# A change to a kernel

A Trainium2 kernel in raw Bass. Each change is traced through the code before it is run; then its result is given, and at the end why.

## The inputs

From the reference program:

~~~python
D_MODEL = 1024
BATCH = 1
SEQ = 1024
DEPTH = 2
DEC_BATCH = 8
DEC_SEQ = 1
PAST_LEN = 8192
PAGE_SIZE = 128
D_MIX = D_MODEL
S5_WIDTH = D_MIX // 4
S5_GROUP = 16
S5_GROUPS = S5_WIDTH // S5_GROUP
S5_STATE = 64
S5_DT_MIN = 1e-3
S5_DT_MAX = 1e-1
MLA_HEADS = 8
MLA_NOPE = 64
MLA_ROPE = 32
MLA_V = 64
MLA_WIDTH = MLA_HEADS * MLA_V
MLA_Q_LORA = D_MODEL // 4
MLA_KV_LORA = D_MODEL // 8
MLA_SCALE = (MLA_NOPE + MLA_ROPE) ** -0.5
ROPE_THETA = 10000.0
GLA_HEADS = 4
GLA_WIDTH = D_MIX - S5_WIDTH - MLA_WIDTH
GLA_DV = GLA_WIDTH // GLA_HEADS
GLA_DK = GLA_DV // 2
GLA_GATE_RANK = 16
GLA_GATE_NORM = 16.0
GLA_CHUNK = 64
D_FF = 11 * D_MODEL // 4
CONV_W = 3
QBLOCK = 128
RMS_EPS = 1e-6
NEG_INF = -1e30
IN_SPLITS = (S5_WIDTH, MLA_Q_LORA, MLA_KV_LORA, MLA_ROPE, GLA_HEADS * GLA_DK, GLA_HEADS * GLA_DK, GLA_WIDTH, GLA_GATE_RANK, GLA_WIDTH)
D_IN = sum(IN_SPLITS)
kernel_name = 'hymba_style_s5_mla_gla_convglu_step'
~~~

The reference program's inputs, by name, type and shape:

~~~text
x_prompt: float32 [1, 1024, 1024]
x_sample: float32 [8, 1, 1024]
cache_mla_ckv: float32 [2, 640, 128, 128]
cache_mla_krope: float32 [2, 640, 128, 32]
page_table: int32 [8, 64]
state_s5: float32 [2, 8, 16, 64, 2]
state_gla: float32 [2, 8, 4, 32, 64]
state_ffn_conv: float32 [2, 8, 2, 2816]
norm_mix_g: float32 [2, 1024]
w_in: float32 [2, 1024, 1456]
s5_a_re: float32 [2, 16, 64]
s5_a_im: float32 [2, 16, 64]
s5_log_dt: float32 [2, 16]
s5_b_re: float32 [2, 16, 64, 16]
s5_b_im: float32 [2, 16, 64, 16]
s5_c_re: float32 [2, 16, 16, 64]
s5_c_im: float32 [2, 16, 16, 64]
s5_d: float32 [2, 256]
s5_w_glu: float32 [2, 256, 256]
s5_b_glu: float32 [2, 256]
mla_q_norm_g: float32 [2, 256]
mla_w_qb: float32 [2, 256, 768]
mla_kv_norm_g: float32 [2, 128]
mla_w_uk: float32 [2, 128, 8, 64]
mla_w_uv: float32 [2, 128, 8, 64]
gla_w_gate: float32 [2, 16, 128]
gla_b_gate: float32 [2, 128]
gla_norm_g: float32 [2, 256]
w_out: float32 [2, 1024, 1024]
norm_ffn_g: float32 [2, 1024]
w_ffn_in: float32 [2, 1024, 5632]
ffn_conv_w: float32 [2, 3, 2816]
ffn_conv_b: float32 [2, 2816]
w_ffn_out: float32 [2, 2816, 1024]
norm_final_g: float32 [1024]
~~~

## The kernel

This version passes the check below. Parts that the changes do not touch are left out, as marked.

~~~python
import math
import concourse.bass as bass
from concourse import mybir
F32 = mybir.dt.float32
F32R = mybir.dt.float32r
I32 = mybir.dt.int32
U32 = mybir.dt.uint32
ALU = mybir.AluOpType
ACT = mybir.ActivationFunctionType
AX = mybir.AxisListType.X
P = 128
D_MODEL = 1024
SEQ = 1024
DEPTH = 2
SAMPLES = 8
PAST_LEN = 8192
PAGE = 128
TOKENS = SEQ + SAMPLES
NSPLIT = 3
NCOL = TOKENS // NSPLIT
KT = D_MODEL // P
S5_GROUPS, S5_CH, S5_STATE = 16, 16, 64
S5_STEP = 8
S5_CHUNKS = SEQ // S5_STEP
S5_LOG, S5_LEVELS = 3, 7
HEADS, NOPE, ROPE, V_DIM, LATENT, Q_LORA = 8, 64, 32, 64, 128, 256
MLA_SCALE = (NOPE + ROPE) ** -0.5
GLA_HEADS, GLA_DK, GLA_DV, GLA_RANK, GLA_CHUNK = 4, 32, 64, 16, 64
# ... lines 29 to 31 left out
EPS = 1e-6
NEG = -1e30
QT = SEQ // P
# ... lines 35 to 52 left out
class Steps:
    def __init__(self, eng, sem, base=0):
        self.eng, self.sem, self.base, self.n = eng, sem, base, 0
    def link(self, ins):
        self.n += 1
        ins.then_inc(self.sem, 1)
        self.eng.wait_ge(self.sem, self.base + self.n)
V_MIX, V_FFN, V_FIN, V_CW, V_CB, V_D, V_BGLU, V_QN, V_KVN, V_BG, V_GN = 0, 8, 16, 24, 90, 112, 114, 116, 118, 119, 120
def n3(t):
    return t.rearrange("p (n j) -> p n j", n=NSPLIT)
class Trunk:
    def __init__(self, nc, I, O, scratch):
        self.nc, self.I, self.O, self.scratch = nc, I, O, scratch
# ... lines 66 to 69 left out
        self.hc = sb("hc", [P, KT, TOKENS])
        self.big = sb("big", [P, FT * TOKENS])
        self.wring = sb("wring", [P, 3 * D_FF])
        at = lambda name, shape, word, dt=F32R: nc.alloc_sbuf_tensor_at(name, shape, dt, offset=base + 4 * word)
# ... lines 74 to 101 left out
        self.ps = nc.alloc_psum_tensor("ps", [P, 8, 512], F32)
    def sb(self, name, shape, dt=F32):
        return self.nc.alloc_sbuf_tensor(name, shape, dt)
    def sem(self, name):
        s = self.nc.alloc_semaphore(name)
        self.sems.append(s)
        return s
# ... lines 109 to 112 left out
    def C(self, name, w=None):
        a, n = CONST_AT[name]
        return self.cst[:, a:a + (w or n)]
    def T(self, i, n=1):
        return self.big[:, i * TOKENS:(i + n) * TOKENS]
    def W(self, a, n):
        return self.wring[:, a:a + n]
    def V(self, c, n=1):
        return self.vec[:, c:c + n]
    def psn(self, b):
        return self.ps[:, b:b + NSPLIT, 0:NCOL]
    def product(self, pe, bank, pairs, ready=None):
        last = None
        for k, (lhsT, rhs) in enumerate(pairs):
            if ready:
                ready(k)
            for n in range(NSPLIT):
                last = pe.matmul(self.ps[0:lhsT.shape[1], bank + n, 0:NCOL], lhsT, rhs[:, n * NCOL:(n + 1) * NCOL],
                                 start=(k == 0), stop=(k == len(pairs) - 1))
        return last
    def split_product(self, pe, bank, terms, ready=None):
        last = None
# ... lines 135 to 142 left out
    def of_layer(self, name):
# ... lines 144 to 146 left out
    def setup(self):
        nc, I, ps, xT, hc, big, vec, cst, idx_f = self.nc, self.I, self.ps, self.xT, self.hc, self.big, self.vec, self.cst, self.idx_f
        ident = self.C("ident", P)
# ... lines 150 to 167 left out
            def _(sp):
                sp.dma_start(cst[:, :], I["consts"]).then_inc(z_const, 16)
                x = I["x_prompt"].rearrange("b (t p) d -> p (b t) d", p=P)
                sp.dma_start(xrow[:, 0:4], x[:, 0:4]).then_inc(z_x[0], 16)
                sp.dma_start(xsrow, I["x_sample"].rearrange("b s d -> (b s) d")).then_inc(z_x[1], 16)
                sp.dma_start(table, I["page_table"].rearrange("b n -> (b n)").partition_broadcast(P)).then_inc(z_load, 16)
                sp.dma_start(xrow[:, 4:8], x[:, 4:8]).then_inc(z_x[1], 16)
                sp.dma_start(vec[:, V_FIN:V_FIN + KT], I["norm_final_g"].rearrange("(k p) -> p k", p=P)).then_inc(z_load, 16)
                sp.wait_ge(z_load, 32)
# ... lines 177 to 253 left out
    def project(self):
        nc, ps, xT, hc, rstd, wring, s5par = self.nc, self.ps, self.xT, self.hc, self.rstd, self.wring, self.s5par
        L, T, V, C = self.of_layer, self.T, self.V, self.C
# ... lines 257 to 291 left out
        ones, ident = C("ones"), C("ident", P)
# ... lines 293 to 298 left out
        big = self.big
# ... lines 300 to 310 left out
        with nc.Block() as block:
            @block.gpsimd
            def _(pool):
                rows = L("s5_a_re").rearrange("g p -> p g"), L("s5_a_im").rearrange("g p -> p g")
# ... lines 315 to 338 left out
            def _(sp):
                sp.dma_start(V(V_MIX, KT), L("norm_mix_g").rearrange("(k p) -> p k", p=P)).then_inc(a_vec, 16)
                sp.dma_start(self.wg[:, :], L("gla_w_gate")).then_inc(a_gate, 16)
                for m, (_, parts) in enumerate(tiles):
                    before = [j for j in range(m) if home[j] == home[m]]
                    if before:
                        sp.wait_ge(a_mm, before[-1] + 1)
                    if home[m] == 2:
                        sp.wait_ge(a_prep, 1)
                    for src, n, at in parts:
                        sp.dma_start(slot(m, "raw")[:, :, at:at + n], w_in[:, :, src:src + n]).then_inc(a_w[home[m]], 16)
                sp.wait_ge(a_gate, 16)
# ... lines 351 to 411 left out
            def _(dve):
                s = Steps(dve, a_dve)
                TT, TS, STT = dve.tensor_tensor, dve.tensor_scalar, dve.scalar_tensor_tensor
# ... lines 415 to 551 left out
                    elif m + 2 < len(tiles):
                        low_weights(m + 2)
    def gla_homes(self):
# ... lines 555 to 561 stand in the diff
        b_u = self.sem("b_u")
        b_ud = self.sem("b_ud")
# ... lines 564 to 576 left out
        b_hs = self.sem("b_hs")
# ... lines 578 to 582 left out
        b_yt = self.sem("b_yt")
        b_du = self.sem("b_du")
        b_ge = self.sem("b_ge")
        b_g = self.sem("b_g")
        b_sg = self.sem("b_sg")
# ... lines 588 to 591 left out
        b_ga = self.sem("b_ga")
        b_pre = self.sem("b_pre")
# ... lines 594 to 599 stand in the diff
        XW = YW + SAMPLES
        Z, G = self.Z, self.G
# ... lines 602 to 608 stand in the diff
        uP = W(2048, 2 * TOKENS).rearrange("p (m n) -> p m n", m=2)
        misc = W(2048 + 32 * HW, 8448 - 2048 - 32 * HW)
        hraw, h0, h0s, vs, hs, h1 = (misc[:, i * P:(i + 1) * P] for i in (0, 3, 4, 5, 6, 7))
        hd = misc[:, P:3 * P].rearrange("p (o q) -> p o q", o=2)
        hrow = misc[:, 8 * P:10 * P].rearrange("p (o q) -> p o q", o=2)
# ... lines 614 to 620 stand in the diff
        su, sy = self.scratch["s5_u"], self.scratch["s5_y"]
        turn_c, turn_s = (hc[:, m:m + 2, :].rearrange("p m n -> p (m n)")[:, 0:16 * S5_CHUNKS] for m in (0, 6))
        decay = big[:, R1:R1 + 16 * S5_CHUNKS]
        work = hc[:, 2:5, :].rearrange("p m n -> p (m n)")
        half1, half2 = work[:, 0:1024], work[:, 1024:2048]
# ... lines 626 to 631 stand in the diff
            @block.sync
            def _(sp):
                sp.dma_start(wglu, L("s5_w_glu").rearrange("(k p) c -> p k c", p=P)).then_inc(b_in, 16)
                sp.dma_start(hraw, L("state_s5").rearrange("b g p r -> (b g) (p r)")).then_inc(b_in, 16)
# ... lines 636 to 640 left out
                for s in range(S5_STEP):
# ... lines 642 to 647 left out
                for t in range(S5_STEP):
                    dst = sy[:, t, :].rearrange("(g c) k -> c g k", g=16)
                    sp.dma_start(dst, Y[16 * t:16 * t + 16, :, :]).then_inc(b_yd, 16)
                sp.wait_ge(b_yd, 16 * S5_STEP)
                for m in range(2):
# ... lines 653 to 668 stand in the diff
                    last = pe.matmul(ps[:, 0, g * 16:g * 16 + 16], Z[:, g].rearrange("p i c -> p (i c)"), self.ck[:, g, :],
                                     start=True, stop=True)
                last.then_inc(b_k, 1)
                for q in range(4):
                    for g in range(4 * q, 4 * q + 4):
                        last = pe.transpose(ps[:, 1 + q, (g % 4) * P:(g % 4 + 1) * P], Z[:, g].rearrange("p i c -> p (i c)"), ident)
                    last.then_inc(b_k, 1)
                pe.wait_ge(b_ke, 1)
                for t in range(S5_STEP):
# ... lines 678 to 690 left out
                self.product(pe, 5, [(self.wg[:, :], T(8)[0:GLA_RANK, :])]).then_inc(b_z, 1)
# ... lines 692 to 727 left out
                pe.wait_ge(b_hs, 1)
                pe.transpose(ps[:, 6, 0:P], hs, ident)
                pe.transpose(ps[0:16, 6, P:2 * P], h1[:, 0:16], ident).then_inc(b_ht, 1)
# ... lines 731 to 737 left out
                for m in range(2):
                    last = pe.transpose(ps[0:8, 7, m * P:(m + 1) * P], T(4 + m)[:, SEQ:TOKENS], ident)
                last.then_inc(b_gt, 1)
                pe.wait_ge(b_zs, 1)
                pe.wait_ge(b_gte, 2)
                for bank in range(2):
                    pe.matmul(ps[:, bank, :], W(1024, P), C("chunk_reset")[:, 0:512], start=True, stop=True)
                pe.wait_ge(b_pre, 4)
                pe.wait_ge(b_ye, 6)
                for q in range(2):
# ... lines 748 to 758 stand in the diff
                    act.activation(uP[:, m, 0:SEQ].rearrange("p (s k) -> p s k", s=S5_STEP),
                                   T(m)[:, 0:SEQ].rearrange("p (k s) -> p s k", s=S5_STEP), ACT.Copy).then_inc(b_u, 1)
# ... lines 761 to 776 left out
                act.activation(n3(gate), self.psn(5), ACT.Identity, bias=V(V_BG)).then_inc(b_gz, 1)
# ... lines 778 to 784 left out
                act.activation(soft, gate, ACT.Abs).then_inc(b_ga, 1)
                act.wait_ge(b_ga, 1)
# ... lines 787 to 792 stand in the diff
                    act.activation(Y[:, 3 * i:3 * i + n, :].rearrange("p g k -> p (g k)"), ps[:, i, 0:n * YW], ACT.Copy).then_inc(b_ye, 1)
                act.wait_ge(b_ht, 1)
# ... lines 795 to 798 left out
                for q in range(4):
                    act.wait_ge(b_gt, q + 1)
                    act.activation(vt[:, 2 * q:2 * q + 2, :].rearrange("p t c -> p (t c)"), ps[:, q, :], ACT.Copy).then_inc(b_gte, 1)
                act.wait_ge(b_gt, 5)
                act.activation(vt[0:8, 8, :], ps[0:8, 7, 0:256], ACT.Copy).then_inc(b_gte, 1)
                act.wait_ge(b_pre, 1)
                act.activation(E, b, ACT.Exp).then_inc(b_ga, 1)
                act.wait_ge(b_pre, 2)
                act.activation(kl, kl, ACT.Exp).then_inc(b_ga, 1)
                act.activation(ke, b, ACT.Exp, scale=-1.0).then_inc(b_ga, 1)
# ... lines 809 to 821 stand in the diff
                STT, TT = dve.scalar_tensor_tensor, dve.tensor_tensor
                cs = [t.rearrange("p (g k) -> p g k", g=16) for t in (turn_c, turn_s)]
# ... lines 824 to 872 left out
                TT(hs.rearrange("p (b g) -> p g b", g=16), gb(h0), gb(vs), ALU.add).then_inc(b_hs, 1)
                dve.wait_ge(b_ga, 3)
                s.link(dve.tensor_scalar(gate, gate, 0.0, 1.0 / GLA_NORM, ALU.min, ALU.mult))
                s.link(STT(gate, soft, -1.0 / GLA_NORM, gate, ALU.mult, ALU.add))
                dve.tensor_tensor_scan(b, C("chunk_reset"), gate, 0.0, ALU.mult, ALU.add).then_inc(b_pre, 1)
                dve.wait_ge(b_pre, 1)
                dve.wait_ge(b_y, 6)
                ch = lambda t: t[:, 0:SEQ].rearrange("p (c i) -> p c i", i=GLA_CHUNK)
                dve.memset(kl[:, SEQ:TOKENS], 0.0)
                TT(ch(kl), ch(b)[:, :, 63:64].to_broadcast([P, 16, 64]), ch(b), ALU.subtract).then_inc(b_pre, 1)
                dve.wait_ge(b_ga, 4)
                STT(qe, T(2), GLA_DK ** -0.5, E, ALU.mult, ALU.mult).then_inc(b_pre, 1)
                dve.wait_ge(b_ga, 5)
# ... lines 886 to 1053 stand in the diff
                        dve.wait_ge(c_o, n - 1)
                    TT(attm[n % 2], ps[:, 2:6, 0:P], gmask.unsqueeze(1).to_broadcast([P, 4, P]),
                       ALU.mult).then_inc(c_attm, 1)
                    dve.wait_ge(c_prod, n + 1)
                    for z in range(2):
                        c = 2 * n + z
                        end = c * GLA_CHUNK + GLA_CHUNK - 1
                        STT(S[(c + 1) % RING], S[c % RING], E[:, end:end + 1], ps[:, z, 256 * (n % 2):256 * (n % 2) + 256],
                            ALU.mult, ALU.add).then_inc(c_st, 1)
                        dve.wait_ge(c_st, c + 2)
                def variance(n):
                    w = P if n < NB else SAMPLES
                    sn = st[0:w, 4 * (n % 2):4 * (n % 2) + 4]
# ... lines 1067 to 1084 stand in the diff
                                   ALU.mult, ALU.mult)
                    last.then_inc(c_fin, 1)
                front(0)
                for n in range(NB):
# ... lines 1089 to 1103 stand in the diff
        ident, ones, swap, causal = C("ident", P), C("ones"), C("rope_swap"), C("causal")
        d_tab = self.sem("d_tab")
        d_sq = self.sem("d_sq")
# ... lines 1107 to 1139 left out
        at = [1344]
        def take(n):
            at[0] += n
            return W(at[0] - n, n)
# ... lines 1144 to 1149 left out
        st = W(256, 16)
        self.qs = qs = W(1024, 64).rearrange("p (b h) -> p b h", b=8)
        self.qr = qr = W(1088, 64).rearrange("p (b h) -> p b h", b=8)
        self.ckv_s, self.kpe_s, self.ct_s = W(1184, 8), self.wring[0:ROPE, 1192:1200], self.wring[0:8, 1200:1328]
        vt = big[:, 5 * TOKENS:5 * TOKENS + QT * 512].rearrange("p (t c) -> p t c", t=QT)
# ... lines 1155 to 1194 left out
        with nc.Block() as block:
# ... lines 1196 to 1224 left out
            def _(pool):
                pool.wait_ge(d_n, 2)
                for pair in keys:
                    for k in pair:
                        pool.tensor_copy(k[NOPE:KQ, 0:SEQ], T(4)[NOPE:KQ, 0:SEQ]).then_inc(d_kp, 1)
                pool.wait_ge(d_kp, 4)
                pool.tensor_copy(self.idx_i[:, :, :], self.idx_f[:, :, :]).then_inc(e_idx, 1)
                pool.wait_ge(e_idx, 1)
                pool.wait_ge(e_s, (PAIRS - 1) * NV)
                for i in range(4):
                    at = bass.IndirectOffsetOnAxis(self.idx_i[:, 0, i:i + 1].bitcast(U32), 0)
                    pool.indirect_dma_start(self.first_rope[:, i, :], None, self.rope_rows, at).then_inc(self.first_r, 16)
                for i in range(4):
                    at = bass.IndirectOffsetOnAxis(self.idx_i[:, LAPS, i:i + 1].bitcast(U32), 0)
                    pool.indirect_dma_start(self.first_keys[i], None, self.ckv_rows, at).then_inc(self.first_k, 16)
# ... lines 1240 to 1359 left out
            def _(act):
# ... lines 1361 to 1403 left out
                def output(u):
# ... lines 1405 to 1407 left out
                    act.activation(otok[p % 2][:, q, z * V_DIM:(z + 1) * V_DIM], ps[:, 6, 0:V_DIM], ACT.Copy,
                                   scale=st[:, 4 + u % 2:5 + u % 2]).then_inc(e_oe, 1)
# ... lines 1410 to 1433 left out
            def _(dve):
                TT, TS, STT = dve.tensor_tensor, dve.tensor_scalar, dve.scalar_tensor_tensor
# ... lines 1436 to 1467 left out
                def rotated(p, z):
                    rows = slice(ROPE * z, ROPE * z + ROPE)
# ... lines 1470 to 1520 left out
    def mla_sample(self):
        nc, ps, hc, big = self.nc, self.ps, self.hc, self.big
        L, T, V, C, W = self.of_layer, self.T, self.V, self.C, self.W
        ident = C("ident", P)
# ... lines 1525 to 1545 left out
        at = {"big": 0, "wring": 1344}
        def take(n, where="wring"):
            a = at[where]
            at[where] = a + n
            assert at[where] <= {"big": FT * TOKENS, "wring": 3 * D_FF}[where]
            return (big if where == "big" else self.wring)[:, a:a + n]
# ... lines 1552 to 1573 left out
        st = take(32)
# ... lines 1575 to 1583 left out
        S_BANK, V_BANK, RING = 3, (5, 6), ((0, 1), (2, 7))
# ... lines 1585 to 1608 left out
        with nc.Block() as block:
            @block.sync
            def _(sp):
                sp.dma_start(wuv, L("mla_w_uv").rearrange("l h n -> l (h n)")).then_inc(f_wuv, 16)
                sp.wait_ge(f_s, 2 * GR - 1)
                for m in range(2):
                    sp.dma_start(self.out_raw(m).rearrange("p (k c) -> p k c", k=KT), w_out[:, :, m * P:(m + 1) * P]).then_inc(self.first_w, 16)
                    if m == 0:
                        sp.wait_ge(self.first_w, 16)
                sp.wait_ge(f_wuv, 16)
# ... lines 1619 to 1772 left out
            def _(dve):
# ... lines 1774 to 1848 left out
                for z in range(2):
                    rows = slice(64 * z, 64 * z + 64)
                    dve.tensor_copy(hc[rows, 2:6, SEQ:TOKENS], v[rows, :, z, :])
    def out_raw(self, m):
        at = (2, 3, 4, 5, 0, 1, 6, 7)[m] * D_MODEL
        return self.stream_raw[:, :, :].rearrange("p k n -> p (k n)")[:, at:at + D_MODEL]
    def out_and_ffn(self):
        nc, ps, xT, hc, rstd = self.nc, self.ps, self.xT, self.hc, self.rstd
        L, V, C, vec = self.of_layer, self.V, self.C, self.vec
        ident, ones = C("ident", P), C("ones")
# ... lines 1859 to 1915 left out
        LINKS = 5
# ... lines 1917 to 1933 left out
        with nc.Block() as block:
# ... lines 1935 to 1965 left out
            def _(pool):
                pool.wait_ge(o_sum, KT - 2)
                for x in g:
                    last = pool.memset(x[:, 0:2], 0.0)
                last.then_inc(g_ce, 1)
# ... lines 1971 to 2123 left out
            def _(dve):
                TT, TS, STT = dve.tensor_tensor, dve.tensor_scalar, dve.scalar_tensor_tensor
# ... lines 2126 to 2165 left out
                def up(i, parity):
                    for t in range(2):
                        f = 2 * i + t
                        last = last_pair(i) and t == 1
                        st = Steps(dve, g_dve, f * LINKS)
# ... lines 2171 to 2214 left out
    def final(self):
        nc, ps, xT, hc, big, rstd = self.nc, self.ps, self.xT, self.hc, self.big, self.rstd
        C, V = self.C, self.V
        ident, ones = C("ident", P), C("ones")
# ... lines 2219 to 2227 left out
        RING = 3
        order = {}
        with nc.Block() as block:
# ... lines 2231 to 2258 left out
            def _(act):
                act.activation(square, xT[:, KT - 1, :], ACT.Square).then_inc(h_sq, 1)
                act.activation(self.small[:, 16:17], ones[:, 0:1], ACT.Sqrt)
                for k in range(2):
                    act.activation(hc[:, k, :], xT[:, k, :], ACT.Copy, scale=V(V_FIN + k)).then_inc(h_ga, 1)
                act.wait_ge(h_var, 2)
                for r in roots:
                    last = act.activation(r, r, ACT.Sqrt)
                last.then_inc(h_sd, 1)
                act.wait_ge(h_r, 2)
                for t, w in tiles:
                    act.wait_ge(h_tr, order[t, 0])
                    dst = y[:, t, 0:HALF] if t < QT else ysm[:, 0:HALF]
                    act.activation(dst, ps[0:w, t % RING, :], ACT.Copy, scale=root[0:w, t:t + 1]).then_inc(h_ea, 1)
            @block.vector
            def _(dve):
                for k in range(2, 4):
                    dve.tensor_scalar(hc[:, k, :], xT[:, k, :], V(V_FIN + k), None, ALU.mult).then_inc(h_gd, 1)
                dve.wait_ge(h_ss, 1)
                for r, x in zip(roots, (ps[:, 7, 0:QT], ps[0:SAMPLES, 7, QT:QT + 1])):
                    dve.tensor_scalar(r, x, 1.0 / D_MODEL, EPS, ALU.mult, ALU.add).then_inc(h_var, 1)
                dve.wait_ge(h_sd, 1)
                for r in roots:
                    dve.reciprocal(r, r).then_inc(h_r, 1)
                dve.wait_ge(h_r, 2)
                dve.wait_ge(h_g, 16)
                for t, w in tiles:
                    dve.wait_ge(h_tr, order[t, 1])
                    dst = y[:, t, HALF:] if t < QT else ysm[:, HALF:]
                    dve.scalar_tensor_tensor(dst, ps[0:w, RING + t % RING, :], root[0:w, t:t + 1], g_row[0:w, :],
                                             ALU.mult, ALU.mult).then_inc(h_ed, 1)
            @block.sync
            def _(sp):
                sp.dma_start(g_row, self.I["norm_final_g"][HALF:D_MODEL].partition_broadcast(P)).then_inc(h_g, 16)
                to = self.O["y_prompt"].rearrange("b (t p) d -> t p (b d)", p=P)
                for t, w in tiles:
                    sp.wait_ge(h_ea, t + 1)
                    sp.wait_ge(h_ed, t + 1)
                    if t < QT:
                        sp.dma_start(to[t], y[:, t, :]).then_inc(h_out, 16)
                    else:
                        sp.dma_start(self.O["y_sample"].rearrange("b s d -> (b s) d"), ysm).then_inc(h_out, 16)
                sp.wait_ge(h_out, 16 * (QT + 1))
OUTPUTS = {
    "y_prompt": (1, SEQ, D_MODEL), "y_sample": (SAMPLES, 1, D_MODEL),
    "new_ckv_prompt": (DEPTH, 1, QT, PAGE, LATENT), "new_krope_prompt": (DEPTH, 1, QT, PAGE, ROPE),
    "new_s5_prompt": (DEPTH, 1, S5_GROUPS, S5_STATE, 2), "new_gla_prompt": (DEPTH, 1, GLA_HEADS, GLA_DK, GLA_DV),
    "new_conv_prompt": (DEPTH, 1, 2, D_FF), "new_ckv_sample": (DEPTH, SAMPLES, 1, LATENT),
    "new_krope_sample": (DEPTH, SAMPLES, 1, ROPE), "new_s5_sample": (DEPTH, SAMPLES, S5_GROUPS, S5_STATE, 2),
    "new_gla_sample": (DEPTH, SAMPLES, GLA_HEADS, GLA_DK, GLA_DV), "new_conv_sample": (DEPTH, SAMPLES, 2, D_FF),
}
def trunk(nc, I, O, scratch):
    t = Trunk(nc, I, O, scratch)
    t.setup()
# ... lines 2313 to 2319 stand in the diff
def shape_constants():
    import numpy as np
    c = {n: np.zeros((P, w), np.float32) for n, w in CONSTS}
    r = np.arange(P)
    c["ident"][r, r] = 1
# ... lines 2325 to 2327 left out
    c["gla_mask"][:] = (r[:, None] <= r[None, :]) & (r[:, None] // GLA_CHUNK == r[None, :] // GLA_CHUNK)
    c["head_block"][:] = r[:, None] // GLA_DK == np.arange(GLA_HEADS * GLA_DV)[None, :] // GLA_DV
# ... lines 2330 to 2343 left out
def kernel(**inputs):
# ... lines 2345 to 2350 left out
    I = {n: nc.dram_tensor(f"in_{n}", a.shape, mybir.dt.from_np(a.dtype), kind="ExternalInput").ap() for n, a in arrays.items()}
    O = {n: nc.dram_tensor(f"out_{n}", s, F32, kind="ExternalOutput").ap() for n, s in OUTPUTS.items()}
    scratch = {"s5_u": nc.dram_tensor("scratch_u", (2 * P, TOKENS), F32, kind="Internal").ap(),
               "s5_y": nc.dram_tensor("scratch_y", (2 * P, S5_STEP, SAMPLES + S5_CHUNKS), F32, kind="Internal").ap(),
               "gla_v": nc.dram_tensor("scratch_v", (SAMPLES, GLA_HEADS * GLA_DV), F32, kind="Internal").ap()}
# ... lines 2356 to 2359 left out
~~~

## The check

Each version is built for the chip and then run in the instruction-level simulator with its race detector on. The run must end, and the outputs must be finite and agree with the reference within bounds. A version can fail by a data race, a semaphore race, a deadlock, NaN or inf, wrong values, a read of memory that it has not written, or a refusal by the build. The simulator fills memory that was never written with NaN and refuses most reads of bytes that still belong to an earlier tile.

## Change 1, to the kernel above

~~~diff
--- before.py
+++ after.py
@@ -555,7 +555,7 @@
         vt = self.big[:, 18 * TOKENS:18 * TOKENS + 9 * 256].rearrange("p (t c) -> p t c", t=9)
         klt = self.big[:, 18 * TOKENS + 9 * 256:18 * TOKENS + 9 * 256 + SEQ].rearrange("p (t c) -> p t c", t=QT)
         return self.T(13), self.T(14), self.T(15), self.T(16), self.T(17), vt, klt
-    def s5(self):
+    def s5_gla(self):
         nc, ps, hc, big = self.nc, self.ps, self.hc, self.big
         L, T, V, C, W, par = self.of_layer, self.T, self.V, self.C, self.W, self.par
         ident, half_swap = C("ident", P), C("half_swap")
@@ -594,6 +594,26 @@
         b_gt = self.sem("b_gt")
         b_gte = self.sem("b_gte")
         b_zs = self.sem("b_zs")
+        c_in = self.sem("c_in")
+        c_silu = self.sem("c_silu")
+        c_dve = self.sem("c_dve")
+        c_zero = self.sem("c_zero")
+        c_prod = self.sem("c_prod")
+        c_oc = self.sem("c_oc")
+        c_att = self.sem("c_att")
+        c_attm = self.sem("c_attm")
+        c_st = self.sem("c_st")
+        c_o = self.sem("c_o")
+        c_var = self.sem("c_var")
+        c_sd = self.sem("c_sd")
+        c_on = self.sem("c_on")
+        c_ot = self.sem("c_ot")
+        c_fin = self.sem("c_fin")
+        c_vs = self.sem("c_vs")
+        c_vb = self.sem("c_vb")
+        c_sn = self.sem("c_sn")
+        c_sb = self.sem("c_sb")
+        c_out = self.sem("c_out")
         R1 = 13 * TOKENS
         HW = SAMPLES + 1 + S5_CHUNKS
         YW = SAMPLES + S5_CHUNKS
@@ -602,7 +622,6 @@
         X = big[:, R1 + 4112:R1 + 4112 + 16 * XW].rearrange("p (g k) -> p g k", g=16)
         W1T = big[:, R1 + 6416:R1 + 6416 + 2048].rearrange("p (g q) -> p g q", g=16)
         wglu = big[:, R1 + 8736:R1 + 9248].rearrange("p (k c) -> p k c", k=2)
-        sgm = W(2048, 2 * TOKENS)
         Tm = W(0, 2048).rearrange("p (g t c) -> p g t c", g=16, t=S5_STEP)
         v = W(2048, 16 * S5_CHUNKS).rearrange("p (g k) -> p g k", g=16)
         H = W(2048 + 16 * HW, 16 * HW).rearrange("p (g k) -> p g k", g=16)
@@ -614,7 +633,7 @@
         gb = lambda t: t.rearrange("p (g b) -> p g b", g=16)
         Y = hc[:, 2:5, :].rearrange("p m n -> p (m n)")[:, 0:16 * YW].rearrange("p (g k) -> p g k", g=16)
         kst = hc[:, 5, 0:256]
-        yT = hc[:, 6:8, :]
+        yT, sgm = hc[:, 2:4, :], hc[:, 4:6, :]
         gate = hc.rearrange("p m n -> p (m n)")[:, 2 * TOKENS + 16 * YW:3 * TOKENS + 16 * YW]
         soft = big[:, R1 + 7464:R1 + 7464 + TOKENS]
         E, b, qe, ke, kl, vt, klt = self.gla_homes()
@@ -626,6 +645,27 @@
         ta, tb, w = misc[:, 10 * P:10 * P + 512], hc[:, 5, 512:1024], W(2048, 16 * S5_CHUNKS)
         quarter = lambda t, q: t[:, 512 * q:512 * q + 512]
         of_quarter = lambda t, q: t[:, 4 * q:4 * q + 4, :].rearrange("p g k -> p (g k)")
+        gmask = C("gla_mask")
+        RING = 6
+        at = [0]
+        def take(n):
+            at[0] += n
+            return W(at[0] - n, n)
+        attm = [take(512).rearrange("p (h i) -> p h i", h=4) for _ in range(2)]
+        S = [take(256) for _ in range(RING)]
+        osb = [take(256) for _ in range(2)]
+        sq = take(256)
+        st = take(8)
+        s0 = take(512).rearrange("p (b v) -> p b v", b=8)
+        vb = take(512).rearrange("p (b v) -> p b v", b=8)
+        snbd = take(2048).rearrange("p (b c) -> p b c", b=8)
+        qs = take(64)
+        SC = GLA_DK ** -0.5
+        NB = QT
+        glu = [(m, n) for m in range(2) for n in range(NSPLIT)]
+        GLU_AT = {4: (0, 1, 2, 3), 5: (4, 5)}
+        def glu_out(i):
+            return ps[:, 2 + i % 4, P:P + NCOL]
         V_BANKS = 6
         SWAP_V, SWAP_W = (6, 7, 6, 7), (2, 3, 4, 5)
         with nc.Block() as block:
@@ -653,16 +693,31 @@
                     rows = sy[m * P:(m + 1) * P]
                     sp.dma_start(yT[:, m, 0:SEQ].rearrange("p (t k) -> p t k", t=S5_STEP), rows[:, :, SAMPLES:YW]).then_inc(b_yt, 16)
                     sp.dma_start(yT[:, m, SEQ:TOKENS], rows[:, 0, 0:SAMPLES]).then_inc(b_yt, 16)
+                sp.dma_start(s0, L("state_gla").rearrange("b h d v -> (h d) b v")).then_inc(c_in, 16)
+                sp.wait_ge(b_gte, 5)
+                sp.dma_start(self.scratch["gla_v"], vt[0:SAMPLES, 8, :]).then_inc(c_vs, 16)
                 sp.wait_ge(b_hrow, 2)
                 sp.dma_start(L("new_s5_sample").rearrange("b g p r -> (b g) (p r)"), hrow[:, 0, :]).then_inc(b_out, 16)
                 sp.dma_start(L("new_s5_prompt").rearrange("b g p r -> (b g) (p r)"), hrow[0:16, 1, :]).then_inc(b_out, 16)
+                sp.wait_ge(c_vs, 16)
+                for h in range(GLA_HEADS):
+                    sp.dma_start(vb[32 * h:32 * h + 32], self.scratch["gla_v"][:, 64 * h:64 * h + 64].partition_broadcast(32)).then_inc(c_vb, 16)
+                sp.wait_ge(c_sn, 1)
+                sp.dma_start(L("new_gla_sample").rearrange("b h d v -> (h d) b v"), s0).then_inc(c_out, 16)
+                sp.wait_ge(c_st, 2 * NB + 1)
+                for h in range(GLA_HEADS):
+                    sp.dma_start(L("new_gla_prompt")[0, h], S[2 * NB % RING][32 * h:32 * h + 32, 64 * h:64 * h + 64]).then_inc(c_out, 16)
                 sp.wait_ge(b_out, 32)
+                sp.wait_ge(c_out, 16 * 5)
             @block.gpsimd
             def _(pool):
                 pool.memset(X[:, :, 0:SAMPLES], 0.0)
                 pool.memset(X[:, :, YW:XW], 0.0).then_inc(b_zero, 1)
                 pool.wait_ge(b_y, 6)
                 pool.memset(W(1024, 256), 0.0).then_inc(b_zs, 1)
+                pool.wait_ge(b_hs, 1)
+                pool.memset(qs, 0.0)
+                pool.memset(snbd, 0.0).then_inc(c_zero, 1)
             @block.tensor
             def _(pe):
                 for g in range(16):
@@ -748,11 +803,72 @@
                     for j in range(4):
                         last = pe.transpose(ps[:, 4 + q, j * P:(j + 1) * P], kl[:, (4 * q + j) * P:(4 * q + j + 1) * P], ident)
                     last.then_inc(b_gt, 1)
+                def first(n):
+                    if n >= 1:
+                        pe.wait_ge(c_attm, n)
+                    for h in range(GLA_HEADS):
+                        rows = slice(32 * h, 32 * h + 32)
+                        pe.matmul(ps[:, 2 + h, 0:P], ke[rows, n * P:(n + 1) * P], qe[rows, n * P:(n + 1) * P],
+                                  start=True, stop=True).then_inc(c_att, 1)
+                    if n >= 1:
+                        pe.wait_ge(c_st, 2 * n + 1)
+                    for h in range(GLA_HEADS):
+                        for z in range(2):
+                            last = pe.matmul(ps[32 * h:32 * h + 32, z, 256 * (n % 2) + 64 * h:256 * (n % 2) + 64 * h + 64],
+                                             klt[64 * z:64 * z + 64, n, 32 * h:32 * h + 32], vt[64 * z:64 * z + 64, n, 64 * h:64 * h + 64],
+                                             start=True, stop=True)
+                    last.then_inc(c_prod, 1)
+                def second(n):
+                    pe.wait_ge(c_attm, n + 1)
+                    pe.wait_ge(c_st, 2 * n + 2)
+                    if n >= 2:
+                        pe.wait_ge(c_oc, n - 1)
+                        pe.wait_ge(c_fin, n - 1)
+                    for z in range(2):
+                        pe.matmul(ps[64 * z:64 * z + 64, 6 + n % 2, 0:256], qe[:, n * P + 64 * z:n * P + 64 * z + 64], S[(2 * n + z) % RING],
+                                  start=True, stop=False)
+                    for h in range(GLA_HEADS):
+                        last = pe.matmul(ps[:, 6 + n % 2, 64 * h:64 * h + 64], attm[n % 2][:, h, :], vt[:, n, 64 * h:64 * h + 64],
+                                         start=False, stop=(h == 3))
+                    last.then_inc(c_o, 1)
+                def third(n):
+                    pe.wait_ge(c_on, n + 1)
+                    if n >= 2:
+                        pe.wait_ge(c_fin, n - 1)
+                    w = P if n < NB else SAMPLES
+                    for m in range(2):
+                        last = pe.transpose(ps[:, 6 + n % 2, 256 + m * P:256 + m * P + w], osb[n % 2][0:w, m * P:(m + 1) * P], ident[0:w, 0:w])
+                    last.then_inc(c_ot, 1)
+                def gate_product(i):
+                    m, n = glu[i]
+                    if i == 0:
+                        pe.wait_ge(b_ge, 4)
+                    if i >= 4:
+                        pe.wait_ge(b_sg, i - 3)
+                    for k in range(2):
+                        last = pe.matmul(glu_out(i), wglu[:, k, m * P:(m + 1) * P], yT[:, k, n * NCOL:(n + 1) * NCOL],
+                                         start=(k == 0), stop=(k == 1))
+                    last.then_inc(b_g, 1)
                 pe.wait_ge(b_hrow, 2)
                 pe.wait_ge(b_gte, 7)
-                pe.wait_ge(b_ge, 4)
-                for m in range(2):
-                    self.product(pe, 2 + 3 * m, [(wglu[:, k, m * P:(m + 1) * P], yT[:, k, :]) for k in range(2)]).then_inc(b_g, 1)
+                first(0)
+                for n in range(NB):
+                    if n + 1 < NB:
+                        first(n + 1)
+                    second(n)
+                    for i in GLU_AT.get(n, ()):
+                        gate_product(i)
+                    if n >= 1:
+                        third(n - 1)
+                pe.wait_ge(c_sb, GLA_HEADS)
+                pe.wait_ge(c_oc, NB - 1)
+                pe.wait_ge(c_fin, NB - 1)
+                for i in range(SAMPLES):
+                    last = pe.matmul(ps[0:SAMPLES, 6 + NB % 2, 0:256], qs.rearrange("p (b c) -> p b c", b=8)[:, i, :], snbd[:, i, :],
+                                     start=(i == 0), stop=(i == SAMPLES - 1))
+                last.then_inc(c_o, 1)
+                third(NB - 1)
+                third(NB)
             @block.scalar
             def _(act):
                 for m in range(2):
@@ -787,6 +903,8 @@
                 act.activation(soft, soft, ACT.Exp, scale=-1.0).then_inc(b_ga, 1)
                 act.wait_ge(b_ga, 2)
                 act.activation(soft, soft, ACT.Ln, bias=1.0).then_inc(b_ga, 1)
+                for m in range(2):
+                    act.activation(T(6 + m), T(6 + m), ACT.Silu).then_inc(c_silu, 1)
                 for i in range(6):
                     act.wait_ge(b_y, i + 1)
                     n = 3 if i < 5 else 1
@@ -809,13 +927,33 @@
                 for q in range(2):
                     act.wait_ge(b_gt, 6 + q)
                     act.activation(klt[:, 4 * q:4 * q + 4, :].rearrange("p t c -> p (t c)"), ps[:, 4 + q, :], ACT.Copy).then_inc(b_gte, 1)
-                for m in range(2):
+                def gelu(m):
                     act.wait_ge(b_du, 2 * m + 2)
                     act.activation(yT[:, m, 0:SEQ], yT[:, m, 0:SEQ], ACT.Gelu_apprx_tanh).then_inc(b_ge, 1)
                     act.activation(yT[:, m, SEQ:TOKENS], yT[:, m, SEQ:TOKENS], ACT.Gelu_apprx_tanh).then_inc(b_ge, 1)
-                for m in range(2):
-                    act.wait_ge(b_g, m + 1)
-                    act.activation(n3(sgm[:, m * TOKENS:(m + 1) * TOKENS]), self.psn(2 + 3 * m), ACT.Sigmoid, bias=V(V_BGLU + m)).then_inc(b_sg, 1)
+                def sigmoid(i):
+                    m, n = glu[i]
+                    act.wait_ge(b_g, i + 1)
+                    act.activation(sgm[:, m, n * NCOL:(n + 1) * NCOL], glu_out(i), ACT.Sigmoid, bias=V(V_BGLU + m)).then_inc(b_sg, 1)
+                for n in range(NB + 1):
+                    w = P if n < NB else SAMPLES
+                    act.wait_ge(c_o, n + 1)
+                    if n >= 2:
+                        act.wait_ge(c_ot, n - 1)
+                    act.activation(osb[n % 2][0:w], ps[0:w, 6 + n % 2, 0:256], ACT.Copy)
+                    act.activation(sq[0:w], ps[0:w, 6 + n % 2, 0:256], ACT.Square, scale=GLA_DV ** -0.5).then_inc(c_oc, 1)
+                    act.wait_ge(c_var, n + 1)
+                    act.activation(st[0:w, 4 * (n % 2):4 * (n % 2) + 4], st[0:w, 4 * (n % 2):4 * (n % 2) + 4], ACT.Sqrt).then_inc(c_sd, 1)
+                    if n == 3:
+                        gelu(0)
+                        gelu(1)
+                    for i in GLU_AT.get(n, ()):
+                        sigmoid(i)
+                    if n == 6:
+                        act.wait_ge(c_zero, 1)
+                        act.wait_ge(c_sn, 1)
+                        for h in range(GLA_HEADS):
+                            act.activation(snbd[32 * h:32 * h + 32, :, 64 * h:64 * h + 64], s0[32 * h:32 * h + 32], ACT.Copy).then_inc(c_sb, 1)
             @block.vector
             def _(dve):
                 s = Steps(dve, b_dve)
@@ -886,168 +1024,32 @@
                 TT(kl, T(3), kl, ALU.mult).then_inc(b_pre, 1)
                 dve.wait_ge(b_ga, 6)
                 TT(ke, T(3), ke, ALU.mult).then_inc(b_pre, 1)
-                dve.wait_ge(b_yt, 64)
-                for m in range(2):
-                    STT(yT[:, m, 0:SEQ].rearrange("p (t k) -> p t k", t=S5_STEP),
-                        T(m)[:, 0:SEQ].rearrange("p (k t) -> p t k", t=S5_STEP), V(V_D + m),
-                        yT[:, m, 0:SEQ].rearrange("p (t k) -> p t k", t=S5_STEP), ALU.mult, ALU.add).then_inc(b_du, 1)
-                    STT(yT[:, m, SEQ:TOKENS], T(m)[:, SEQ:TOKENS], V(V_D + m), yT[:, m, SEQ:TOKENS], ALU.mult, ALU.add).then_inc(b_du, 1)
-                for m in range(2):
-                    dve.wait_ge(b_sg, m + 1)
-                    sm = sgm[:, m * TOKENS:(m + 1) * TOKENS]
-                    TT(hc[:, m, 0:SEQ].rearrange("p (k t) -> p t k", t=S5_STEP), yT[:, m, 0:SEQ].rearrange("p (t k) -> p t k", t=S5_STEP),
-                       sm[:, 0:SEQ].rearrange("p (t k) -> p t k", t=S5_STEP), ALU.mult)
-                    TT(hc[:, m, SEQ:TOKENS], yT[:, m, SEQ:TOKENS], sm[:, SEQ:TOKENS], ALU.mult)
-    def gla(self):
-        nc, ps, hc, big = self.nc, self.ps, self.hc, self.big
-        L, T, V, C, W = self.of_layer, self.T, self.V, self.C, self.W
-        ident, gmask, hblock = C("ident", P), C("gla_mask"), C("head_block")
-        c_in = self.sem("c_in")
-        c_act = self.sem("c_act")
-        c_dve = self.sem("c_dve")
-        c_zero = self.sem("c_zero")
-        c_prod = self.sem("c_prod")
-        c_oc = self.sem("c_oc")
-        c_att = self.sem("c_att")
-        c_attm = self.sem("c_attm")
-        c_st = self.sem("c_st")
-        c_o = self.sem("c_o")
-        c_var = self.sem("c_var")
-        c_sd = self.sem("c_sd")
-        c_on = self.sem("c_on")
-        c_ot = self.sem("c_ot")
-        c_fin = self.sem("c_fin")
-        c_vs = self.sem("c_vs")
-        c_vb = self.sem("c_vb")
-        c_sn = self.sem("c_sn")
-        c_sb = self.sem("c_sb")
-        c_out = self.sem("c_out")
-        E, b, qe, ke, kl, vt, klt = self.gla_homes()
-        RING = 6
-        at = [0]
-        def take(n):
-            at[0] += n
-            return W(at[0] - n, n)
-        attm = [take(512).rearrange("p (h i) -> p h i", h=4) for _ in range(2)]
-        S = [take(256) for _ in range(RING)]
-        osb = [take(256) for _ in range(2)]
-        sq = take(256)
-        st = take(8)
-        s0 = take(512).rearrange("p (b v) -> p b v", b=8)
-        vb = take(512).rearrange("p (b v) -> p b v", b=8)
-        snbd = take(2048).rearrange("p (b c) -> p b c", b=8)
-        qs = take(64)
-        SC = GLA_DK ** -0.5
-        NB = QT
-        with nc.Block() as block:
-            @block.sync
-            def _(sp):
-                sp.dma_start(s0, L("state_gla").rearrange("b h d v -> (h d) b v")).then_inc(c_in, 16)
-                sp.dma_start(self.scratch["gla_v"], vt[0:SAMPLES, 8, :]).then_inc(c_vs, 16)
-                sp.wait_ge(c_vs, 16)
-                for h in range(GLA_HEADS):
-                    sp.dma_start(vb[32 * h:32 * h + 32], self.scratch["gla_v"][:, 64 * h:64 * h + 64].partition_broadcast(32)).then_inc(c_vb, 16)
-                sp.wait_ge(c_sn, 1)
-                sp.dma_start(L("new_gla_sample").rearrange("b h d v -> (h d) b v"), s0).then_inc(c_out, 16)
-                sp.wait_ge(c_st, 2 * NB + 1)
-                for h in range(GLA_HEADS):
-                    sp.dma_start(L("new_gla_prompt")[0, h], S[2 * NB % RING][32 * h:32 * h + 32, 64 * h:64 * h + 64]).then_inc(c_out, 16)
-                sp.wait_ge(c_out, 16 * 5)
-            @block.gpsimd
-            def _(pool):
-                pool.memset(qs, 0.0)
-                pool.memset(snbd, 0.0).then_inc(c_zero, 1)
-            @block.tensor
-            def _(pe):
-                def first(n):
-                    if n >= 1:
-                        pe.wait_ge(c_attm, n)
-                    for h in range(GLA_HEADS):
-                        rows = slice(32 * h, 32 * h + 32)
-                        pe.matmul(ps[:, 2 + h, 0:P], ke[rows, n * P:(n + 1) * P], qe[rows, n * P:(n + 1) * P],
-                                  start=True, stop=True).then_inc(c_att, 1)
-                    if n >= 1:
-                        pe.wait_ge(c_st, 2 * n + 1)
-                    for h in range(GLA_HEADS):
-                        for z in range(2):
-                            last = pe.matmul(ps[32 * h:32 * h + 32, z, 256 * (n % 2) + 64 * h:256 * (n % 2) + 64 * h + 64],
-                                             klt[64 * z:64 * z + 64, n, 32 * h:32 * h + 32], vt[64 * z:64 * z + 64, n, 64 * h:64 * h + 64],
-                                             start=True, stop=True)
-                    last.then_inc(c_prod, 1)
-                def second(n):
-                    pe.wait_ge(c_attm, n + 1)
-                    pe.wait_ge(c_st, 2 * n + 2)
-                    if n >= 2:
-                        pe.wait_ge(c_oc, n - 1)
-                        pe.wait_ge(c_fin, n - 1)
-                    for z in range(2):
-                        pe.matmul(ps[64 * z:64 * z + 64, 6 + n % 2, 0:256], qe[:, n * P + 64 * z:n * P + 64 * z + 64], S[(2 * n + z) % RING],
-                                  start=True, stop=False)
-                    for h in range(GLA_HEADS):
-                        last = pe.matmul(ps[:, 6 + n % 2, 64 * h:64 * h + 64], attm[n % 2][:, h, :], vt[:, n, 64 * h:64 * h + 64],
-                                         start=False, stop=(h == 3))
-                    last.then_inc(c_o, 1)
-                def third(n):
-                    pe.wait_ge(c_on, n + 1)
-                    if n >= 2:
-                        pe.wait_ge(c_fin, n - 1)
-                    w = P if n < NB else SAMPLES
-                    for m in range(2):
-                        last = pe.transpose(ps[:, 6 + n % 2, 256 + m * P:256 + m * P + w], osb[n % 2][0:w, m * P:(m + 1) * P], ident[0:w, 0:w])
-                    last.then_inc(c_ot, 1)
-                first(0)
-                for n in range(NB):
-                    if n + 1 < NB:
-                        first(n + 1)
-                    second(n)
-                    if n >= 1:
-                        third(n - 1)
-                pe.wait_ge(c_sb, GLA_HEADS)
-                pe.wait_ge(c_oc, NB - 1)
-                pe.wait_ge(c_fin, NB - 1)
-                for i in range(SAMPLES):
-                    last = pe.matmul(ps[0:SAMPLES, 6 + NB % 2, 0:256], qs.rearrange("p (b c) -> p b c", b=8)[:, i, :], snbd[:, i, :],
-                                     start=(i == 0), stop=(i == SAMPLES - 1))
-                last.then_inc(c_o, 1)
-                third(NB - 1)
-                third(NB)
-            @block.scalar
-            def _(act):
-                for m in range(2):
-                    act.activation(T(6 + m), T(6 + m), ACT.Silu).then_inc(c_act, 1)
-                for n in range(NB + 1):
-                    w = P if n < NB else SAMPLES
-                    act.wait_ge(c_o, n + 1)
-                    if n >= 1:
-                        act.wait_ge(c_var, n)
-                    if n >= 2:
-                        act.wait_ge(c_ot, n - 1)
-                    act.activation(osb[n % 2][0:w], ps[0:w, 6 + n % 2, 0:256], ACT.Copy)
-                    act.activation(sq[0:w], ps[0:w, 6 + n % 2, 0:256], ACT.Square).then_inc(c_oc, 1)
-                    act.wait_ge(c_var, n + 1)
-                    act.activation(st[0:w, 4 * (n % 2):4 * (n % 2) + 4], st[0:w, 4 * (n % 2):4 * (n % 2) + 4], ACT.Sqrt).then_inc(c_sd, 1)
-                    if n == 4:
-                        act.wait_ge(c_zero, 1)
-                        act.wait_ge(c_sn, 1)
-                        for h in range(GLA_HEADS):
-                            act.activation(snbd[32 * h:32 * h + 32, :, 64 * h:64 * h + 64], s0[32 * h:32 * h + 32], ACT.Copy).then_inc(c_sb, 1)
-            @block.vector
-            def _(dve):
-                s = Steps(dve, c_dve)
-                TT, TS, STT = dve.tensor_tensor, dve.tensor_scalar, dve.scalar_tensor_tensor
+                gs = Steps(dve, c_dve)
+                TS = dve.tensor_scalar
                 dve.sem_inc(c_st, 1)
                 b64 = lambda t: t.unsqueeze(2).to_broadcast([P, 8, 64])
                 def sample(part):
                     if part == 0:
                         dve.wait_ge(c_zero, 1)
-                        s.link(TS(qs[:, 0:64:9], T(2)[:, SEQ:TOKENS], SC, None, ALU.mult))
+                        gs.link(TS(qs[:, 0:64:9], T(2)[:, SEQ:TOKENS], SC, None, ALU.mult))
                         dve.wait_ge(c_in, 16)
-                        s.link(TT(s0, s0, b64(E[:, SEQ:TOKENS]), ALU.mult))
+                        gs.link(TT(s0, s0, b64(E[:, SEQ:TOKENS]), ALU.mult))
                     elif part == 1:
                         dve.wait_ge(c_vb, 64)
-                        s.link(TT(vb, vb, b64(T(3)[:, SEQ:TOKENS]), ALU.mult))
+                        gs.link(TT(vb, vb, b64(T(3)[:, SEQ:TOKENS]), ALU.mult))
                     else:
                         TT(s0, s0, vb, ALU.add).then_inc(c_sn, 1)
+                def residual(m):
+                    dve.wait_ge(b_yt, 64)
+                    STT(yT[:, m, 0:SEQ].rearrange("p (t k) -> p t k", t=S5_STEP),
+                        T(m)[:, 0:SEQ].rearrange("p (k t) -> p t k", t=S5_STEP), V(V_D + m),
+                        yT[:, m, 0:SEQ].rearrange("p (t k) -> p t k", t=S5_STEP), ALU.mult, ALU.add).then_inc(b_du, 1)
+                    STT(yT[:, m, SEQ:TOKENS], T(m)[:, SEQ:TOKENS], V(V_D + m), yT[:, m, SEQ:TOKENS], ALU.mult, ALU.add).then_inc(b_du, 1)
+                def gated(m):
+                    dve.wait_ge(b_sg, 3 * m + 3)
+                    TT(hc[:, m, 0:SEQ].rearrange("p (k t) -> p t k", t=S5_STEP), yT[:, m, 0:SEQ].rearrange("p (t k) -> p t k", t=S5_STEP),
+                       sgm[:, m, 0:SEQ].rearrange("p (t k) -> p t k", t=S5_STEP), ALU.mult)
+                    TT(hc[:, m, SEQ:TOKENS], yT[:, m, SEQ:TOKENS], sgm[:, m, SEQ:TOKENS], ALU.mult)
                 def front(n):
                     dve.wait_ge(c_att, 4 * n + 4)
                     if n >= 2:
@@ -1067,18 +1069,18 @@
                     if n >= 2:
                         dve.wait_ge(c_on, n - 1)
                     dve.wait_ge(c_oc, n + 1)
-                    s.link(dve.tensor_reduce(sn, sq[0:w].rearrange("p (h v) -> p h v", h=4), AX, ALU.add))
-                    TS(sn, sn, 1.0 / GLA_DV, EPS, ALU.mult, ALU.add).then_inc(c_var, 1)
+                    gs.link(dve.tensor_reduce(sn, sq[0:w].rearrange("p (h v) -> p h v", h=4), AX, ALU.add))
+                    TS(sn, sn, EPS, None, ALU.add).then_inc(c_var, 1)
                 def normalize(n):
                     w = P if n < NB else SAMPLES
                     o4 = osb[n % 2][0:w].rearrange("p (h v) -> p h v", h=4)
                     sn = st[0:w, 4 * (n % 2):4 * (n % 2) + 4]
                     dve.wait_ge(c_sd, n + 1)
-                    s.link(dve.reciprocal(sn, sn))
+                    gs.link(dve.reciprocal(sn, sn))
                     TT(o4, o4, sn.unsqueeze(2).to_broadcast([w, 4, 64]), ALU.mult).then_inc(c_on, 1)
-                def gate(n):
+                def finish(n):
                     dve.wait_ge(c_ot, n + 1)
-                    dve.wait_ge(c_act, 2)
+                    dve.wait_ge(c_silu, 2)
                     w = P if n < NB else SAMPLES
                     for m in range(2):
                         last = STT(hc[:, 6 + m, n * P:n * P + w], ps[:, 6 + n % 2, 256 + m * P:256 + m * P + w], V(V_GN + m), T(6 + m)[:, n * P:n * P + w],
@@ -1089,15 +1091,20 @@
                     if n + 1 < NB:
                         front(n + 1)
                     if n >= 1:
-                        gate(n - 1)
+                        finish(n - 1)
                     variance(n)
                     normalize(n)
-                    if 2 <= n <= 4:
-                        sample(n - 2)
-                gate(NB - 1)
+                    if n in (1, 2):
+                        residual(n - 1)
+                    if 3 <= n <= 5:
+                        sample(n - 3)
+                    if n == 6:
+                        gated(0)
+                finish(NB - 1)
                 variance(NB)
                 normalize(NB)
-                gate(NB)
+                gated(1)
+                finish(NB)
     def mla_prompt(self):
         nc, ps, hc, rstd, big = self.nc, self.ps, self.hc, self.rstd, self.big
         L, T, V, C, W = self.of_layer, self.T, self.V, self.C, self.W
@@ -2313,7 +2320,7 @@
     t.end_stage()
     with nc.Fori(0, DEPTH) as layer:
         t.layer = layer
-        for stage in (t.project, t.s5, t.gla, t.mla_prompt, t.mla_sample, t.out_and_ffn):
+        for stage in (t.project, t.s5_gla, t.mla_prompt, t.mla_sample, t.out_and_ffn):
             stage()
             t.end_stage()
     t.final()
~~~

### Trace

1. The hunks in order.
 - `s5` becomes `s5_gla`. The `c_*` semaphores move in, and `c_act` becomes `c_silu`.
 - `sgm` leaves `W(2048, ...)` for `hc[:, 4:6]`. `yT` moves from `hc[:, 6:8]` to `hc[:, 2:4]`.
 - The GLA buffers (`attm`, `S`, `osb`, `sq`, `st`, `s0`, `vb`, `snbd`, `qs`) are taken at `W(0..6472)` inside the same block. `glu_out(i)` is bank `2 + i % 4`, columns 128:472.
 - SP, Pool, PE, ACT and DVE each append the GLA work. Six gate products and sigmoids run at n = 4 and 5, gelu at n = 3, `residual` at 1 and 2, `gated` at 6 and the end.
 - The mean's 1/64 moves into the Square's scale. `gla` is deleted, and the stage list loses it.

2. Word addresses in `wring`: `attm` 0..1024, `S` 1024..2560, `osb` 2560..3072, `sq` 3072..3328, `st` to 3336, `s0` to 3848, `vb` to 4360, `snbd` to 6408, `qs` to 6472. S5 holds `Tm` 0..2048, `v`/`w` 2048..4096, `H` 4240..6432 and `misc` from 6432 (`hraw` first). Do the new writes fall on live S5 data? DVE writes `attm` and `S` after its `dve.wait_ge(b_y, 6)`, so PE has finished with `Tm`. Pool's memset of `snbd` and `qs` follows `pool.wait_ge(b_y, 6)` and `pool.wait_ge(b_hs, 1)`, which covers PE's product reads of `H` and DVE's use of what came from `hraw`. `vb` loads after `b_hrow` 2. `s0` loads after `b_yd`; the last readers of `w` on DVE are in left-out lines, so that one stays open.

3. `S[0]` is `W(1024, 256)`, zeroed by Pool with `b_zs`. PE waits `b_zs` before the `chunk_reset` matmuls, and DVE's first `STT` on `S[0]` waits `c_prod` 1, which PE raises later. That read is ordered.

4. `hc` overlaps, counted from the start of `hc[:, 2]`: `Y` 0..2176, `gate` 2176..3208, `yT` 0..2064, `sgm` 2064..4128. The `yT` DMAs follow `sp.wait_ge(b_yd, 16 * S5_STEP)`, so `Y` has been stored. `sgm` is written after `b_g`, after `b_ge` 4, after `b_du`, which DVE raises after its scan has read `gate`. Both moves close. `hc[:, 6:8]` held `turn_s`; `finish` writes it on DVE after the `s.link` waits that follow the S5 rotations.

5. Deadlock? Gelu at ACT n=3 needs `b_du` 4, from DVE iterations 1 and 2. PE n=4 needs `b_ge` 4, from ACT n=3, which needs only `c_o` 4 and `c_var` 4. `gate_product(4)` at PE n=5 needs `b_sg` 1, from ACT n=4 after `c_var` 5. DVE reaches that after `finish(3)`, whose `c_ot` 4 comes from `third(3)`, issued after only products 0..3. `gated(0)` at DVE n=6 needs `b_sg` 3, from ACT n=4. ACT n=6 needs `c_sn` 1, from `sample(2)` at DVE n=5. SP's `b_gte` 5 and `b_hrow` 2 come before the loop. No cycle appears.

6. Arithmetic: Square with scale 64^-0.5 gives x²/64, so the sum is the mean and `TS(sn, sn, EPS, None, ALU.add)` completes it. The dropped `act.wait_ge(c_var, n)` is covered by the previous trip's wait for the same value. Each sigmoid slice is 344 columns, and 128 + 344 = 472 fits in 512 fp32.

7. PSUM banks. Before the loop, `b_gte` 7 covers the `klt` evacuations of banks 4 and 5, and `b_hrow` 2 covers bank 6. In `second(n)`, the wait `c_fin >= n - 1` keeps PE's write to columns 0:256 of bank `6 + n % 2` from meeting `finish(n-2)`'s read of columns 256 up. In `first(n)`, `c_st >= 2n + 1` holds the write of one half of banks 0 and 1 until DVE has read the other half. Both guards separate disjoint columns, so they go by bank.

8. Do the new gate products keep that guard? At PE n=4: `first(5)` writes banks 2..5 columns 0:128 and brings `c_att` to 24. `second(4)` waits `c_attm` 5, `c_st` 10, `c_oc` 3 and `c_fin` 3. Then `gate_product(0..3)` writes banks 2, 3, 4, 5, columns 128:472, waiting only `b_ge` 4.
 DVE at its n=4 runs `front(5)`: it waits `c_att` 24 and reads `ps[:, 2:6, 0:P]`, all four banks, then raises `c_attm` to 6. PE has waited for only 5. Could another wait order it? `c_st` 11 in `first(5)` comes from `front(4)`; `c_fin` 3 is `finish(2)` at DVE n=3; `b_ge` 4 needs only `b_du` 4 and ACT n=3. None lies after the mask read of `front(5)`. A PE write and a DVE read of the same bank and all quadrants are therefore unordered.

9. The other direction: ACT `sigmoid(0..3)` at its n=4 reads banks 2..5, after copy, Square, `c_var` 5 and Sqrt. PE goes on to `third(3)` (`c_on` 4) and `first(6)`, which waits `c_attm` 6 and then writes columns 0:128 of banks 2..5. No `b_sg` wait stands before `first(6)`; the first is inside `gate_product(4)`, later. So this PE write is unordered with the ACT reads. The mask read of `front(6)` on DVE may also overlap those ACT reads, with its waits for `c_att` 28 and `c_o` 5 between. At n=6, `first(7)` has `b_sg` 2 behind it, from products 4 and 5, but not `sigmoid(4)` or `sigmoid(5)`, which read banks 2 and 3.

10. Do disjoint columns save it? The Trainium skill's PSUM page says that a TensorE write and a ScalarE or VectorE access to one bank and 32-partition quadrant collide even at disjoint columns, that reads against reads collide as well, and that the guard must go by bank and quadrant. The bytes are disjoint, so a detector that looked at bytes alone would be quiet here; the check, however, counts a PSUM bank conflict.

11. Accumulation: `gate_product` issues its two matmuls with nothing between them on PE, so no `start` from the attention clears its bits midway. The gate products' values are sound if the banks do not collide.

12. Weighing: SBUF reuse, waits and arithmetic hold where printed; `s0` against `w` is the one place resting on left-out lines. The fault met first is bank sharing in 2..5, starting with `gate_product(0..3)` against `front(5)` and followed by `first(6)` against the sigmoids. Nothing orders these pairs, though whether they coincide depends on the schedule. The forecast is a race by PSUM bank conflict.

Verdict before the run: it fails with a data race (chance of passing: 27 in 100).

### Result

The version failed with a data race.

~~~text
RaceCondition: Single-core race (core 0)
READ(big) without proper synchronization with prior op WRITE(big) which is DVE instruction #355, but this READ is only synchronized with DVE instructions through #354.
Prior Instruction I-2891 : DVE TensorTensor wait:S[b_ga]>=6 out=[dt.float32@big_set+16512:[[22704, 128], [1, 1032]]] in=[dt.float32@big_set+3096:[[22704, 128], [1, 1032]], dt.float32@big_set+16512:[[22704, 128], [1, 1032]]] op=AluOpType.mult  update:S[b_pre]++1
Current Instruction I-2312 :  PE Matmult wait:S[b_gte]>=7 out=[dt.float32@ps_set+1024:[[4096, 128], [1, 128]]] in=[dt.float32@big_set+15480:[[22704, 32], [1, 128]], dt.float32@big_set+16512:[[22704, 32], [1, 128]]] start_tensor_calc=True stop_tensor_calc=True tile_size=(32, 128) tile_position=(0, 0)  update:S[c_att]++1
  Fil
~~~

## Trying a fix

The message, cut at "Fil", has PE reading `big` at 15480 and 16512, which are `qe` (15 × 1032) and `ke` (16 × 1032), in the first matmul of `first(0)`. Its prior operation is DVE's `TT(ke, T(3), ke, ALU.mult)`, the fifth `b_pre` increment after the scan, `kl` subtraction, `qe` and `kl` product. PE waits for only four. The deleted boundary between `s5` and `gla` supplied the fifth; appending `first(0)` after `b_gte` 7 lost it. PE needs `b_pre` 5 there, once for all trips. The attention and the merged gate products also share banks 2..5 unordered, as steps 8 and 9 found. Products must wait for `front(n + 1)`, so `c_attm` n + 2, and `first(6)` and `first(7)` for `b_sg` 4 and 6.

~~~diff
--- before.py
+++ after.py
@@ -852,9 +852,14 @@
                 pe.wait_ge(b_hrow, 2)
                 pe.wait_ge(b_gte, 7)
+                pe.wait_ge(b_pre, 5)
                 first(0)
                 for n in range(NB):
+                    if n in (5, 6):
+                        pe.wait_ge(b_sg, 4 if n == 5 else 6)
                     if n + 1 < NB:
                         first(n + 1)
                     second(n)
+                    if n in GLU_AT:
+                        pe.wait_ge(c_attm, n + 2)
                     for i in GLU_AT.get(n, ()):
                         gate_product(i)
~~~

`b_pre` 5 orders every read of `ke`. `front(5)` and `front(6)` need only `first` of the same trip and earlier work, so `c_attm` 6 and 7 arrive. ACT reaches `b_sg` 4 after `third(3)` and 6 after `third(4)`, both issued before the new waits, so no cycle forms. Each use of banks 2..5 is then ordered. The remaining risk is a reuse of `wring` or `hc` that rests on left-out lines; passing is more likely than not. Chance of passing: 80 in 100.

The patched version passed the check.

The run confirms that the patched version passes; it was not run on a chip. It does not prove the `c_attm` and `b_sg` waits, since no run had `b_pre` 5 alone. The patch cures the `ke` race and gives up the overlap of gate products with the mask and of `first(6)` and `first(7)` with the sigmoids. "both issued before the new waits" holds for `b_sg`; the `c_attm` 6 and 7 waits precede `third(3)` and `third(4)`, harmlessly, because `front(5)` does not need `third(3)` and `front(6)` does not need `third(4)`.

## Why change 1 failed

Before the change, `s5` and `gla` were separate stages with `t.end_stage()` between them, and that boundary stood between the `ke` multiply and PE's first read. A wait for four increments says nothing of the fifth, and no later PE wait before `first(0)` is shown to follow it. The deciding rule is the Trainium skill's architecture page: engines run in parallel, synchronize only through semaphores, and unsynced access to one memory is a hazard. A chip could therefore read `ke` before or during the multiply and give wrong attention; no run shows how often.

The trace in hindsight. The trace forecast the right outcome by a wrong cause: steps 8 to 10 named PSUM banks 2 to 5, while the message names `ke` in SBUF. The trace never followed `ke` to a `b_pre` 5 wait.

Step 12 is false: "SBUF reuse, waits and arithmetic hold where printed"; PE had waited for `b_pre` 4 of 5. Its "The fault met first is bank sharing" is false too: `first(0)` precedes every gate product. Step 5's "needs only `c_o` 4 and `c_var` 4" omits `c_ot` 2, harmlessly.

The missing order on the banks in steps 8 and 9 recounts correctly, but no run reported it. The patched version supplies that order together with `b_pre` 5, so its pass does not show whether the check would have failed the kernel on the banks. Step 2's `w` doubt and step 7's `b_hrow` claim rest on left-out lines, so step 12's "the one place resting on left-out lines" is false as well.

To carry over. When two stages separated by `end_stage` are merged into one block, list every buffer and PSUM bank that both stages use, and find for each access in the second a wait, a chain of waits or an explicit drain that covers each engine's last conflicting access in the first (PE matmuls against PE matmuls apart, which complete in program order, unless different row tiles of one tiling mode meet in one bank and 32-partition quadrant), here `b_pre` 5 for `ke`.
